# A change to a kernel

A Trainium2 kernel in raw Bass. Each change is traced through the code before it is run; then its result is given, and at the end why.

## The inputs

From the reference program:

~~~python
D_MODEL = 1024
BATCH = 1
SEQ = 256
DEPTH = 1
DEC_BATCH = 1
DEC_SEQ = 1024
PAST_LEN = 512
GRID_W = 64
HEAD_DIM = 128
N_HEADS = D_MODEL // HEAD_DIM
N_KV_HEADS = N_HEADS // 4
Q_BLOCK = 128
ROPE_THETA = 10000.0
ATTN_W = N_HEADS * HEAD_DIM
KV_W = N_KV_HEADS * HEAD_DIM
POOL_WINDOWS = (2, 4, 8, 16)
POOL_GROUPS = len(POOL_WINDOWS)
POOL_W = D_MODEL // 2
POOL_GC = POOL_W // POOL_GROUPS
IN_W = ATTN_W + 2 * KV_W + POOL_W + 2 * D_MODEL
N_EXP_GROUPS = 4
EXP_PER_GROUP = 4
N_EXPERTS = N_EXP_GROUPS * EXP_PER_GROUP
TOP_K = 2
D_EXPERT = 256
EPS = 1e-6
kernel_name = "hybrid_diffusion_prefix_gqa_pool_hiermoe_step"
_drawn_inputs = setup_inputs
def setup_inputs(seed: int = 0) -> dict:
    key = jax.random.key(seed)
    ks = jax.random.split(key, 26)
    f32 = jnp.float32
    nrm = lambda k, shape, s: jax.random.normal(k, shape, f32) * s
    return {
        'x_prompt': nrm(ks[0], (BATCH, SEQ, D_MODEL), 1.0),
        'x_sample': nrm(ks[1], (DEC_BATCH, DEC_SEQ, D_MODEL), 1.0),
        'cache_k': nrm(ks[2], (DEC_BATCH, DEPTH, PAST_LEN, N_KV_HEADS, HEAD_DIM), 1.0),
        'cache_v': nrm(ks[3], (DEC_BATCH, DEPTH, PAST_LEN, N_KV_HEADS, HEAD_DIM), 1.0),
        'c': nrm(ks[4], (DEC_BATCH, D_MODEL), 1.0),
        'c_ctx': nrm(ks[5], (D_MODEL,), 1.0),
        'norm1_g': 1.0 + nrm(ks[6], (DEPTH, D_MODEL), 0.02),
        'norm2_g': 1.0 + nrm(ks[7], (DEPTH, D_MODEL), 0.02),
        'w_ada': nrm(ks[8], (DEPTH, D_MODEL, 6 * D_MODEL), 0.5 * D_MODEL ** -0.5),
        'b_ada': nrm(ks[9], (DEPTH, 6 * D_MODEL), 0.02),
        'w_in': nrm(ks[10], (DEPTH, D_MODEL, IN_W), D_MODEL ** -0.5),
        'q_norm_g': 1.0 + nrm(ks[11], (DEPTH, HEAD_DIM), 0.02),
        'k_norm_g': 1.0 + nrm(ks[12], (DEPTH, HEAD_DIM), 0.02),
        'w_pool': nrm(ks[13], (DEPTH, POOL_GROUPS, POOL_GC, POOL_GC), POOL_GC ** -0.5),
        'pool_scale': 1.0 + nrm(ks[14], (DEPTH, POOL_W), 0.02),
        'w_branch_a': nrm(ks[15], (DEPTH, ATTN_W, D_MODEL), ATTN_W ** -0.5),
        'w_branch_b': nrm(ks[16], (DEPTH, POOL_W, D_MODEL), POOL_W ** -0.5),
        'w_out': nrm(ks[17], (DEPTH, D_MODEL, D_MODEL), D_MODEL ** -0.5),
        'w_router_group': nrm(ks[18], (DEPTH, D_MODEL, N_EXP_GROUPS), D_MODEL ** -0.5),
        'w_router_expert': nrm(ks[19], (DEPTH, D_MODEL, N_EXPERTS), D_MODEL ** -0.5),
        'w_exp_gate': nrm(ks[20], (DEPTH, N_EXPERTS, D_MODEL, D_EXPERT), D_MODEL ** -0.5),
        'w_exp_up': nrm(ks[21], (DEPTH, N_EXPERTS, D_MODEL, D_EXPERT), D_MODEL ** -0.5),
        'w_exp_down': nrm(ks[22], (DEPTH, N_EXPERTS, D_EXPERT, D_MODEL), D_EXPERT ** -0.5),
        'final_norm_g': 1.0 + nrm(ks[23], (D_MODEL,), 0.02),
    }
def setup_inputs(seed=0):
    import zlib
    import numpy as np
    out = dict(_drawn_inputs(seed))
    spreads = {}
    factors = {'cache_k': 8.0,
     'cache_v': 8.0,
     'norm1_g': 2.887,
     'norm2_g': 5.567,
     'q_norm_g': 8.0,
     'k_norm_g': 3.092,
     'pool_scale': 8.0,
     'final_norm_g': 2.902}
    for name, (base, spread) in spreads.items():
        noise = np.random.default_rng([zlib.crc32(name.encode()), seed]).standard_normal(out[name].shape)
        drawn = base * np.exp(spread * noise) if base else spread * noise
        out[name] = __import__('jax').numpy.asarray(drawn.astype(out[name].dtype))
    for name, factor in factors.items():
        out[name] = (out[name] * factor).astype(out[name].dtype)
    return out
~~~

## The kernel

This version passes the check below. Parts that the changes do not touch are left out, as marked.

~~~python
from collections import namedtuple
from contextlib import ExitStack
import numpy as np
import concourse.bass as bass
from concourse import mybir
ALU = mybir.AluOpType
ACT = mybir.ActivationFunctionType
AX = mybir.AxisListType
F32 = mybir.dt.float32
F32R = mybir.dt.float32r
I32 = mybir.dt.int32
P = 128
D = 1024
CTX, LAT, PAST = 256, 1024, 512
TOK = CTX + LAT
TILES = TOK // P
CTX_TILES = CTX // P
KC = D // P
# ... lines 19 to 23 left out
EG, EPG, NE, FE = 4, 4, 16, 256
NR = EG + NE
# ... lines 26 to 29 left out
N_ADA = 6 * D // PAIR
# ... lines 31 to 36 left out
HOME = 2
HOMES = HOME * NE
WHOLE = float(3 << 22)
SPARE = max(min(k * -(-(TOK - HOME * P) // P), (2 * TOK - (HOME * P - P + 1) * k) // P) for k in range(1, NE + 1))
SLOTS = HOMES + SPARE
# ... lines 42 to 54 left out
def build(nc, io, last_block=99):
    with ExitStack() as ctx:
# ... lines 57 to 65 left out
        RA, RHL, RKV, RW, RS, RC = 0, 40 * KB, 120 * KB, 176 * KB, 200 * KB, 205 * KB
        psum = ctx.enter_context(nc.psum_tensor("psum", [P, 4096], F32))
# ... lines 68 to 72 left out
        ident = small("ident", [P, P])
# ... lines 74 to 82 left out
        ssq = small("ssq", [P, TILES])
        rstd = small("rstd", [P, TILES])
        rt = small("rt", [P, TILES])
# ... lines 86 to 95 left out
        xt = at("xt", [P, TILES, D], F32, RA)
# ... lines 97 to 106 left out
        sq_junk = at("sq_junk", [P, D], F32, RHL)
# ... lines 108 to 118 left out
        sq = [at(f"sq{j}", [P, TOK], F32, RKV + (40 + 5 * j) * KB) for j in range(2)]
# ... lines 120 to 133 left out
        for n in ("eps_r x_ss rs_used consts rope wpool_in icnt_in x_sq x_scaled xT_ps xT_outa xT_outd c_in c_sig c_silu fa_mm fa_rows fa_turn fa_mods ada_mm0 ada_mm1 ada_rows0 ada_rows1 ada_turn mods_r0 mods_r1 ada_in0 ada_in1 "
                  "mods_b h_raw h_hi_r h_lo_r w_in0 w_hi0 w_hi1 w_lo0 w_lo1 mm0 mm1 ps_free0 ps_free1 pad0 xp_in xp_used "
                  "d_done gate_r0 gate_r1 gate_st0 gate_st1 py_ps py_out py_st sq_r0 sq_r1 ss_mm rt_sq rt_r rs_mm rs_out q_raw q_sin q_cos q_fin "
                  "k_fin k_hi k_lo kout0 kout1 v_raw vout0 vout1 v_ps v_out_a v_out_d ck_in cache_in cache_hi cache_lo dve_c "
                  "s_q s_scored s_neg_max s_exped s_normed s_turned s_out_a s_out_d s_pv s_pv_out late_raw").split():
# ... lines 139 to 144 left out
        def pass_wait(pool):
            pool.sem_inc(passed, 1)
# ... lines 147 to 160 left out
        with nc.Block() as block:
            @block.sync
            def _(sp):
                sp.dma_start(cc[:], io["cvec"]).then_inc(s["c_in"], 16)
                for t in range(TILES):
                    sp.dma_start(xt[:, t, :], io["x"][t]).then_inc(x_in[t], 16)
                    if t == 0:
                        sp.dma_start(ident[:], io["ident"]).then_inc(s["consts"], 16)
# ... lines 169 to 210 left out
                for c in range(4):
                    sp.wait_ge(s["py_out"], 3 * (c + 1))
                    sp.dma_start(io["poolT"][c], sq[c % 2][:]).then_inc(s["py_st"], 16)
# ... lines 214 to 240 left out
            def _(pe):
                def turn_x(t):
# ... lines 243 to 248 left out
                    for k in range(KC):
                        o = (t % X_BUFS) * 1024 + k * P
                        mm = pe.transpose(psum[:, o:o + P], xt[:, t, k * P:(k + 1) * P], ident[:])
# ... lines 252 to 343 left out
                def sums(n, j):
                    pe.wait_ge(s[f"sq_r{j}"], n + 1)
                    for t in range(TILES):
                        a = par_sets[j] + TOK + t
                        mm = pe.matmul(psum[:, a:a + 96], sq[j][:, t * P:(t + 1) * P], ones[:, 0:96], start=True, stop=True)
                    mm.then_inc(s["ss_mm"], 1)
                def spread(n, j):
                    pe.wait_ge(s["rt_r"], 2 * n + j + 1)
                    pe.wait_ge(s["rs_out"], 2 * (2 * n + j))
                    for t in range(TILES):
                        a = par_sets[j] + TOK + t * P if t < CTX_TILES else AUX[0] + (t - CTX_TILES) * P
                        mm = pe.transpose(psum[:, a:a + P], rt[:, t:t + 1].broadcast_to([P, P]), ident[:])
# ... lines 356 to 363 left out
                def turn_v(n):
# ... lines 365 to 369 left out
                    for r in range(w // P):
                        mm = pe.transpose(psum[:, o + r * P:o + (r + 1) * P], vraw[j][:, g + r * P:g + (r + 1) * P], ident[:])
# ... lines 372 to 386 left out
                def short_turn(z):
# ... lines 388 to 396 left out
                    for c in range(2):
                        for h in range(GRP):
                            o = turned_at(z, c) + h * P
                            mm = pe.transpose(psum[:, o:o + P], sprob[:, h, c * P:(c + 1) * P], ident[:])
# ... lines 401 to 420 left out
            def _(act):
# ... lines 422 to 428 left out
                for t in range(TILES):
# ... lines 430 to 432 left out
                    nc.scalar.activation(sq_junk[:], xt[:, t, :], ACT.Square, accum_out=ssq[:, t:t + 1]).then_inc(s["x_ss"], 1)
                    if t % 2:
                        act.wait_ge(s["x_ss"], t + 1)
                        h = slice(t - 1, t + 1)
                        nc.scalar.activation(rstd[:, h], ssq[:, h], ACT.Sqrt, bias=eps[:], scale=1.0 / D).then_inc(s["x_sq"], 1)
# ... lines 438 to 442 left out
                def split(n, j):
                    act.wait_ge(s["w_in0"], 16 * (n + 1))
                    act.wait_ge(s[f"mm{j}"], n)
                    nc.scalar.copy(w_hi[j][:], w_raw[:, :, j * P:(j + 1) * P]).then_inc(s[f"w_hi{j}"], 1)
                split(0, 0)
                split(0, 1)
# ... lines 449 to 451 left out
                for n in range(XP_PAIRS):
                    for j in range(2):
                        split(n + 1, j)
# ... lines 455 to 462 left out
                        act.sem_inc(s[f"ps_free{j}"], 1)
                with act.Fori(0, GATE_PAIRS) as i:
                    for j in range(2):
# ... lines 466 to 469 left out
                        act.sem_inc(s[f"ps_free{j}"], 1)
                        split(i + G0 + 1, j)
                for c in range(4):
                    for q, (g, w) in enumerate(GROUPS):
# ... lines 474 to 477 left out
                        nc.scalar.mul(sq[c % 2][:, g:g + w], psum[:, AUX[n % 2]:AUX[n % 2] + w],
                                      vecs[:, 66 + c:67 + c]).then_inc(s["py_out"], 1)
                def square(n, j):
# ... lines 481 to 485 left out
                    nc.scalar.activation(sq[j][:], psum[:, par_sets[j]:par_sets[j] + TOK], ACT.Square).then_inc(s[f"sq_r{j}"], 1)
                def root(n, j):
                    act.wait_ge(s["ss_mm"], 2 * n + j + 1)
                    act.wait_ge(s["rs_mm"], 2 * n + j)
                    nc.scalar.activation(rt[:], psum[:, par_sets[j] + TOK:par_sets[j] + TOK + TILES], ACT.Sqrt,
# ... lines 491 to 496 left out
                with act.Fori(0, Q_PAIRS) as i:
                    for j in range(2):
                        square(i, j)
                        split(i + Q0 + 1, j)
                        root(i, j)
                for j in range(2):
                    square(4, j)
                    split(V0, j)
# ... lines 505 to 508 left out
                def v_rows(j):
# ... lines 510 to 515 left out
                    act.sem_inc(s[f"ps_free{j}"], 1)
# ... lines 517 to 519 left out
                def short_exp(z):
                    act.wait_ge(s["s_neg_max"], z + 1)
                    act.wait_ge(s["s_turned"], 2 * z)
                    for g in range(GRP):
                        nc.scalar.activation(sprob[:, g, :], psum[:, AUX[0] + CTX * g:AUX[0] + CTX * (g + 1)], ACT.Exp,
                                             bias=short_nmax[:, g:g + 1], scale=SCALE, accum_out=short_sum[:, g:g + 1]).then_inc(s["s_exped"], 1)
# ... lines 526 to 538 left out
                split(L0, 0)
# ... lines 540 to 544 left out
                split(L0, 1)
# ... lines 546 to 566 left out
            def _(pool):
                def split(n, j):
                    pool.wait_ge(s[f"w_hi{j}"], n + 1)
                    nc.gpsimd.tensor_tensor(w_lo[j][:], w_raw[:, :, j * P:(j + 1) * P], w_hi[j][:], ALU.subtract).then_inc(s[f"w_lo{j}"], 1)
                split(0, 0)
                split(0, 1)
                for n in range(1, G0 + 1):
                    split(n, 0)
                    split(n, 1)
                with pool.Fori(0, GATE_PAIRS) as i:
                    split(i + G0 + 1, 0)
                    split(i + G0 + 1, 1)
                with pool.Fori(0, Q_PAIRS) as i:
                    for j in range(2):
                        split(i + Q0 + 1, j)
# ... lines 582 to 584 left out
                for j in range(2):
                    split(V0, j)
                    if j:
                        split(L0, 0)
# ... lines 589 to 593 left out
                split(L0, 1)
# ... lines 595 to 610 left out
            def _(dve):
                own = Tally(dve, s["dve_c"])
                def inverse(r, a, t):
# ... lines 614 to 616 left out
                    own.step(nc.vector.tensor_scalar(t, t, -0.5, 1.5, ALU.mult, ALU.add))
# ... lines 618 to 620 left out
                dve.sem_inc(s["eps_r"], 1)
# ... lines 622 to 627 left out
                own.step(nc.vector.reduce_sum(sel[:], ident[:].rearrange("p (j r) -> p r j", r=QUAD), AX.X))
                dve.sem_inc(s["c_silu"], 1)
# ... lines 630 to 635 left out
                def turned_mods(c):
                    m = mods[:, c, :]
                    return nc.vector.tensor_tensor(m, psum[:, AUX[1]:AUX[1] + 4].rearrange("p (m q) -> p m q", m=2),
                                                   vecs[:, c].unsqueeze(2).broadcast_to([P, 2, 2]), ALU.add)
# ... lines 640 to 644 left out
                def first_mods(i):
# ... lines 646 to 648 left out
                    dve.sem_inc(s["fa_mods"], 1)
                    if i % 2:
                        a = slice(c - KC, c - KC + 2)
                        own.step(nc.vector.tensor_scalar(m1[:, a, :], mods[:, c:c + 2, :], 1.0, None, ALU.add))
                        own.step(nc.vector.tensor_tensor(m1[:, a, :], m1[:, a, :], vecs[:, 48 + c - KC:50 + c - KC].unsqueeze(2).broadcast_to([P, 2, 2]), ALU.mult))
                def modulate(k):
                    for q, (g, w) in enumerate(STREAMS):
                        v = xnT[:, k, g:g + w]
                        ins = nc.vector.tensor_scalar(v, v, m1[:, k, q:q + 1], mods[:, k, q:q + 1], ALU.mult, ALU.add)
# ... lines 658 to 663 left out
                for t in range(0, TILES, 2):
                    h = slice(t, t + 2)
                    dve.wait_ge(s["x_sq"], t // 2 + 1)
                    own.step(nc.vector.tensor_scalar(nsq[:, h], ssq[:, h], 1.0 / D, EPS, ALU.mult, ALU.add))
                    inverse(rstd[:, h], nsq[:, h], ntmp[:, h])
                    for u in (t, t + 1):
                        nc.vector.tensor_scalar(xt[:, u, :], xt[:, u, :], rstd[:, u:u + 1], None, ALU.mult).then_inc(s["x_scaled"], 1)
# ... lines 671 to 688 left out
                def norm_gain(m, a, g):
                    own.step(nc.vector.tensor_scalar(m[:], mods[:, a:a + KC, :], 1.0, None, ALU.add))
# ... lines 691 to 694 left out
                def loop_mods(n, j):
                    dve.wait_ge(s["ada_turn"], 2 * (n - 4) + j + 1)
                    own.step(turned_mods(bass.ds(4 * n + 2 * j, 2)))
                    dve.sem_inc(s[f"mods_r{j}"], 1)
# ... lines 699 to 704 left out
                dve.sem_inc(s["ada_rows1"], 1)
                dve.sem_inc(s["mods_r1"], 1)
                for c in range(4):
# ... lines 708 to 711 left out
                    own.step(nc.vector.tensor_tensor(win[0][:, 1:XPW], src[:, 0:XPW - 1], src[:, 1:XPW], ALU.add))
                    src, sh = win[0], 1
                    for d in range(c):
                        dst = win[(d + 1) % 2]
                        lo, hi = lo + sh, hi - sh
                        own.step(nc.vector.tensor_tensor(dst[:, lo:hi], src[:, lo - sh:hi - sh], src[:, lo + sh:hi + sh], ALU.add))
# ... lines 718 to 724 left out
                    dve.sem_inc(s["xp_used"], 1)
# ... lines 726 to 728 left out
                    dve.sem_inc(s["d_done"], 1)
# ... lines 730 to 739 left out
                dve.sem_inc(s["mods_b"], 1)
                def norm_rope(n, j, dst_all, dst_parts):
                    dve.wait_ge(s["rt_sq"], 2 * n + j + 1)
                    own.step(nc.vector.tensor_scalar(nsq[:], psum[:, par_sets[j] + TOK:par_sets[j] + TOK + TILES], 1.0 / HD, EPS,
                                                     ALU.mult, ALU.add))
                    inverse(rt[:], nsq[:], ntmp[:])
                    dve.sem_inc(s["rt_r"], 1)
# ... lines 747 to 750 left out
                    dve.sem_inc(s[f"ps_free{j}"], 1)
                    dve.sem_inc(s["rs_used"], 1)
                    dve.sem_inc(s["q_raw"], 1)
# ... lines 754 to 756 left out
                    dve.sem_inc(s["q_sin"], 1)
                    dve.wait_ge(s["q_cos"], 2 * n + j + 1)
                    own.step(nc.vector.tensor_tensor(dst_parts(0, P), dst_parts(0, P), rtmp[:], ALU.add))
# ... lines 760 to 763 left out
                with dve.Fori(0, Q_PAIRS) as i:
                    own.enter(i, 24)
                    for j in range(2):
# ... lines 767 to 769 left out
                        dve.sem_inc(s["q_fin"], 1)
                    own.leave(Q_PAIRS)
                for j in range(2):
                    norm_rope(4, j, kraw[j][:], lambda a, b: kraw[j][a:b, CTX:TOK])
                    dve.sem_inc(s["k_fin"], 1)
# ... lines 775 to 823 left out
        wo_hi = [at(f"wo_hi{k}", [P, D], F32R, RKV + 4 * k * KB) for k in range(KC)]
        WO_AT = [RKV + (32 + 4 * k) * KB for k in range(6)] + [RW, RW + 4 * KB]
        wo_raw = [at(f"wo_raw{k}", [P, D], F32, WO_AT[k]) for k in range(KC)]
        wo_lo = [at(f"wo_lo{k}", [P, D], F32R, WO_AT[k]) for k in range(KC)]
        mh = [at(f"mh{j}", [P, KC, P], F32R, A_AT[j]) for j in range(2)]
        ml = [at(f"ml{j}", [P, KC, P], F32R, A_AT[j] + 4 * KB) for j in range(2)]
        x1 = at("x1", [P, TILES, D], F32, RHL)
        gt1_row, m2_row, sh2_row = ([at(f"{n}{q}", [P, KC, P], F32, RHL + (o + 4 * q) * KB) for q in range(2)]
                                    for n, o in (("gt1_row", 40), ("m2_row", 48), ("sh2_row", 56)))
        h2 = [at(f"h2_{j}", [P, D], F32, RHL + (64 + 4 * j) * KB) for j in range(2)]
# ... lines 834 to 842 left out
        for n in ("b_hi b_lo a_hi a_lo wo_hi wo_lo at_hi at_lo pl_hi pl_lo rows_ps rows_r rows_st mmB mmA b_out a_out a_in0 a_in1 ga_in merged last "
                  "mh ml mmO o_gated o_x1 sq rt turned x1T logit cst_ps consts wr w_scaled casts h2 h2_st0 h2_st1").split():
# ... lines 845 to 867 left out
        for n in ("q_hi_r q_lo_r scored neg_max exped turned0 turned1 turned2 t_hi0 t_hi1 t_hi2 t_lo0 t_lo1 t_lo2 "
                  "pv_unit pv_out dve_c fill zero v_hi v_lo inv spread row").split():
            s["a_" + n] = sem("b2_" + n)
        for n in "gate0 gate1 st".split():
# ... lines 872 to 916 left out
        either = routed("either", [P, TILES, NE], F32R)
        place = routed("place", [P, TILES, NE])
        rsum = routed("rsum", [P, TILES])
        count = routed("count", [P, NE])
        fills = routed("fills", [P, NE, TILES])
        n_tiles, ends, starts = (routed(n, [P, NE]) for n in ("n_tiles", "ends", "starts"))
        sums = routed("sums", [P, NE, NE])
        past = routed("past", [P, SPARE, NE])
        owner = routed("owner", [P, SPARE])
        beyond = routed("beyond", [P, TILES, NE])
# ... lines 927 to 942 left out
        wrow = kept("wrow", [P, SPARE], I32)
# ... lines 944 to 953 left out
        for n in "g_max e_sum e_dif e_w mask ranks onehot ids_ps weights_ps x_row dve_c".split():
# ... lines 955 to 958 left out
        dn_hi = [at(f"dn_hi{q}", [P, 2, D], F32R, RKV + (32 + 8 * q) * KB) for q in range(2)]
        dn_raw = [at(f"dn_raw{q}", [P, 2, D], F32, RKV + (48 + 8 * q) * KB) for q in range(2)]
        dn_lo = [at(f"dn_lo{q}", [P, 2, D], F32R, RKV + (48 + 8 * q) * KB) for q in range(2)]
        xg = [at(f"xg{j}", [P, D], F32, RA + (32 + 4 * j) * KB) for j in range(2)]
# ... lines 963 to 965 left out
        yst = [at(f"yst{j}", [P, D], F32, RHL + (40 + 4 * j) * KB) for j in range(2)]
# ... lines 967 to 974 left out
        w_dn = io["w_dn"].rearrange("(e p) (k n) -> e p k n", p=P, n=D)
        XT_PS, GU_PS, HT_PS, Y_PS = 0, (1024, 1536), 2048, 3072
        GU_FIRST = 6
        for n in ("pool_c xg0 xg1 turned x_hi x_lo gu_in0 gu_in1 dn_in0 dn_in1 gu_hi0 gu_hi1 gu_lo0 gu_lo1 gu_lp0 gu_lp1 dn_hi0 dn_hi1 "
                  "dn_lo0 dn_lo1 gu sig hid_s hid hid_turned hid_hi hid_lo down y_a y_d y_st0 y_st1").split():
            s["e_" + n] = sem("b5_" + n)
        for n in "rows final all".split():
            s["f_" + n] = sem("b6_" + n)
        for n in "pool_c in turned xT gu sig hid_s hid hid_turned hidT down y y_st".split():
            s["o_" + n] = sem("b5b_" + n)
        def over_steps(eng, step):
            with eng.Fori(0, NE // 2 - 1) as i:
                for r in range(4):
                    step(i, r)
            for r, more in enumerate((2, 2, 1, 0)):
                step(NE // 2 - 1, r, more)
        LG, SHIFT, RANKS, COUNTS, IDS, WEIGHTS = 3072, 3584, 0, 512, 1024, 1536
        TURN = 2048
        with nc.Block() as block:
            @block.sync
            def _(sp):
# ... lines 996 to 1005 left out
                for t in range(TILES + 2):
                    sp.dma_start(io["y_sum"][t * P:(t + 1) * P, :], stage[:, 0:D]).then_inc(s["a_fill"], 16)
# ... lines 1008 to 1032 left out
                def load_x(t):
                    sp.dma_start(x1[:, t, :], io["x"][t]).then_inc(landed[t], 16)
# ... lines 1035 to 1094 left out
            def _(pe):
# ... lines 1096 to 1130 left out
                def block_(x, g):
                    if g == 0:
                        pe.wait_ge(s["a_exped"], 4 * x.u + 4)
                    for c in chunks(x, g):
                        b = c % 3
                        pe.wait_ge(s[f"a_t_lo{b}"], uses(x, g))
                        for h in range(GRP):
                            o = TP + 512 * b + h * P
                            k = keys_at(h, c // 4) + c % 4 * P
                            mm = pe.transpose(psum[:, o:o + P], prob[x.par][:, h, k:k + P], ident[:])
# ... lines 1141 to 1143 left out
                def tail(x):
# ... lines 1145 to 1149 left out
                    for h in range(GRP):
                        o = SPREAD + h * P
                        mm = pe.transpose(psum[:, o:o + P], einv[:, x.par, h:h + 1].broadcast_to([P, P]), ident[:])
# ... lines 1153 to 1182 left out
                pe.transpose(psum[0:12 * KC, LG:LG + P], mods[:].rearrange("p c q -> p (c q)"), ident[:])
                pe.transpose(psum[0:2 * KC, LG + P:LG + 2 * P], m2[:].rearrange("p c q -> p (c q)"), ident[:]).then_inc(s["m_rows_ps"], 1)
# ... lines 1185 to 1203 left out
                def turn(t):
                    pe.wait_ge(s["m_o_x1"], t + 1)
                    pe.wait_ge(s["m_x1T"], t)
                    for k in range(KC):
                        mm = pe.transpose(psum[:, TURN + k * P:TURN + (k + 1) * P], x1[:, t, k * P:(k + 1) * P], ident[:])
# ... lines 1209 to 1261 left out
                n = TILES * NE
                m = either[:].rearrange("p t e -> p (t e)")
                pe.matmul(psum[:, RANKS:RANKS + n], before_r[:], m, start=True, stop=False)
                for d in range(1, TILES):
                    mm = pe.matmul(psum[:, RANKS + d * NE:RANKS + n], ones_r[:], m[:, 0:n - d * NE], start=False, stop=(d == TILES - 1))
# ... lines 1267 to 1278 left out
            def _(act):
                def head(x, g):
# ... lines 1281 to 1285 left out
                    nc.scalar.activation(prob[x.par][:, g, 0:x.keys], psum[:, scores_at(x, g):scores_at(x, g) + x.keys], ACT.Exp, bias=nmax[:, x.par, g:g + 1],
                                         scale=SCALE, accum_out=esum[:, x.par, g:g + 1]).then_inc(s["a_exped"], 1)
# ... lines 1288 to 1311 left out
                def prologue():
                    act.sem_inc(s["a_row"], 1)
# ... lines 1314 to 1376 left out
                for t in range(TILES):
# ... lines 1378 to 1381 left out
                    nc.scalar.activation(h2[t % 2][:], x1[:, t, :], ACT.Square, accum_out=ssq[:, t:t + 1]).then_inc(s["m_sq"], 1)
                    act.wait_ge(s["m_sq"], t + 1)
                    nc.scalar.activation(rstd[:, t:t + 1], ssq[:, t:t + 1], ACT.Sqrt, bias=eps[:], scale=1.0 / D).then_inc(s["m_rt"], 1)
                    act.wait_ge(s["m_turned"], t + 1)
                    act.wait_ge(s["m_logit"], t)
                    nc.scalar.copy(x1T[:].rearrange("p k n -> p (k n)"), psum[:, TURN:TURN + D]).then_inc(s["m_x1T"], 1)
# ... lines 1388 to 1395 left out
            def _(pool):
                def split(x, w=None):
                    if not isinstance(x.u, int) or x.u > 1:
                        pool.wait_ge(s["a_scored"], 12 * x.u - 12)
                    if w:
                        pool.wait_ge(s["a_t_lo1"], uses(w, 1) + 1)
                    q = qT[:, x.kv * GRP:(x.kv + 1) * GRP, bass.ds(x.tok, P)]
                    pass_wait(pool)
                    nc.gpsimd.tensor_copy(q_hi[x.par][:], q).then_inc(s["a_q_hi_r"], 1)
                    pool.wait_ge(s["a_q_hi_r"], x.u + 1)
                    if w:
                        pool.wait_ge(s["a_t_lo1"], uses(w, 2) + 1)
                    pass_wait(pool)
                    nc.gpsimd.tensor_tensor(q_lo[x.par][:], q, q_hi[x.par][:], ALU.subtract).then_inc(s["a_q_lo_r"], 1)
                def step(w, x, n, second=False):
                    if n is not None:
                        split(n, w)
                def merge_weights():
                    nc.gpsimd.memset(stage[:, 0:D], 0.0).then_inc(s["a_zero"], 1)
                pool.wait_ge(s["a_q_hi_r"], 1)
                pool.wait_ge(s["a_q_lo_r"], 1)
                over_units(pool, lambda: split(units[1]), step, lambda x: None, merge_weights=merge_weights)
# ... lines 1418 to 1424 left out
            def _(dve):
# ... lines 1426 to 1495 left out
                dve.sem_inc(s["a_pv_out"], 1)
# ... lines 1497 to 1530 left out
                def gated(c, g, w):
                    v = stage[:, g:g + w]
                    own.step(tt(v, v, psum[:, par_sets[c % 2] + g:par_sets[c % 2] + g + w], ALU.mult))
                    return tt(merged[:, c, g:g + w], merged[:, c, g:g + w], v, ALU.add)
                for c in range(KC - 1):
# ... lines 1536 to 1541 left out
                    dve.sem_inc(s["m_a_out"], 1)
                    tt(merged[:, c, :], merged[:, c, :], stage[:], ALU.add).then_inc(s["m_merged"], 1)
# ... lines 1544 to 1550 left out
                for g, w in GROUPS:
                    gated(KC - 1, g, w).then_inc(s["m_last"], 1)
# ... lines 1553 to 1558 left out
                def add_out(t):
# ... lines 1560 to 1564 left out
                    own.step(tt(h2[t % 2][:], psum[:, o:o + D], gt1_row[q][:].rearrange(rows), ALU.mult))
                    dve.sem_inc(s["m_o_gated"], 1)
                    dve.wait_ge(landed[t], X_IN[t])
                    tt(x1[:, t, :], x1[:, t, :], h2[t % 2][:], ALU.add).then_inc(s["m_o_x1"], 1)
                def inverse_root(t):
                    r, a, b = rstd[:, t:t + 1], nsq[:, t:t + 1], ntmp[:, t:t + 1]
                    dve.wait_ge(s["m_rt"], t + 1)
                    own.step(ts(a, ssq[:, t:t + 1], 1.0 / D, EPS, ALU.mult, ALU.add))
# ... lines 1573 to 1575 left out
                    own.step(ts(b, b, -0.5, 1.5, ALU.mult, ALU.add))
                    own.step(tt(r, r, b, ALU.mult))
                def modulate(t):
# ... lines 1579 to 1581 left out
                    own.step(nc.vector.scalar_tensor_tensor(h2[t % 2][:], x1[:, t, :], rstd[:, t:t + 1], m2_row[q][:].rearrange(rows), ALU.mult, ALU.mult))
                    tt(h2[t % 2][:], h2[t % 2][:], sh2_row[q][:].rearrange(rows), ALU.add).then_inc(s["m_h2"], 1)
# ... lines 1584 to 1593 left out
                own.step(tt(logits[:], psum[:, LG:LG + TILES * NR].rearrange("p (t n) -> p t n", n=NR), rstd[:].unsqueeze(2).broadcast_to([P, TILES, NR]), ALU.mult))
                for q, (a, b) in enumerate(((0, CTX_TILES), (CTX_TILES, TILES))):
                    own.step(tt(logits[:, a:b, :], logits[:, a:b, :], shift_logit[:, q:q + 1, :].broadcast_to([P, b - a, NR]), ALU.add))
# ... lines 1597 to 1608 left out
                dve.sem_inc(s["r_g_max"], 1)
# ... lines 1610 to 1614 left out
                own.step(ts(rest[:], pick[0][:], -1.0, 1.0, ALU.mult, ALU.add))
                own.step(tt(rest[:], rest[:], e_in[:], ALU.mult))
                own.step(ts(e_in[:], pick[0][:], -3.0e38, None, ALU.mult))
                own.step(tt(rest[:], rest[:], e_in[:], ALU.add))
                first_max(pick[1], eeq, rest[:], v2[:])
                own.step(tt(v2[:], v2[:], v1[:], ALU.subtract))
                dve.sem_inc(s["r_e_dif"], 1)
                for c in range(2):
                    own.step(tt(chosen[c][:].rearrange("p t e g -> p t g e"), gsel[:].unsqueeze(3).broadcast_to(g44), pick[c][:].unsqueeze(2).broadcast_to(g44), ALU.mult))
                own.step(tt(either[:], chosen[0][:].rearrange("p t e g -> p t (e g)"), chosen[1][:].rearrange("p t e g -> p t (e g)"), ALU.add))
                dve.sem_inc(s["r_mask"], 1)
# ... lines 1626 to 1629 left out
                own.step(ts(v1[:], wexp[:], 1.0, None, ALU.add))
# ... lines 1631 to 1637 left out
                own.step(nc.vector.reduce_sum(count[:], psum[:, COUNTS:COUNTS + TILES * NE].rearrange("p (t e) -> p e t", e=NE), AX.X))
                own.step(tt(fills[:], count[:].unsqueeze(2).broadcast_to([P, NE, TILES]),
                            tabs["tile0"].unsqueeze(1).broadcast_to([P, NE, TILES]), ALU.is_gt))
                own.step(nc.vector.reduce_sum(n_tiles[:], fills[:], AX.X))
                own.step(tt(sums[:], tabs["upto"].rearrange("p (e f) -> p e f", f=NE), n_tiles[:].unsqueeze(1).broadcast_to([P, NE, NE]), ALU.mult))
                own.step(nc.vector.reduce_sum(ends[:], sums[:], AX.X))
                own.step(tt(starts[:], ends[:], n_tiles[:], ALU.subtract))
                te = [P, TILES, NE]
                rank = psum[:, RANKS:RANKS + TILES * NE].rearrange("p (t e) -> p t e", e=NE)
                own.step(ts(starts[:], starts[:], float(P), float(P * (HOMES - HOME)), ALU.mult, ALU.add))
# ... lines 1648 to 1650 left out
                own.step(tt(place[:], rank, tabs["home"].unsqueeze(1).broadcast_to(te), ALU.add))
                own.step(tt(place[:], place[:], beyond[:], ALU.add))
# ... lines 1653 to 1658 left out
                own.step(ts(posA[:], flat, 1.0 / P, -(P - 1) / (2.0 * P), ALU.mult, ALU.add))
                own.step(ts(posA[:], posA[:], WHOLE, None, ALU.add))
                own.step(ts(posA[:], posA[:], -WHOLE, None, ALU.add))
                own.step(nc.vector.scalar_tensor_tensor(posB[:], posA[:], -float(P), flat, ALU.mult, ALU.add))
# ... lines 1663 to 1668 left out
                own.step(tt(hotW[:, :, 0, :], above[:], w_hi_top[:].unsqueeze(2).broadcast_to(ab), ALU.mult))
                tt(hotW[:, :, 1, :], above[:], w_lo_top[:].unsqueeze(2).broadcast_to(ab), ALU.mult).then_inc(s["r_onehot"], 1)
                dve.wait_ge(s["r_ids_ps"], 1)
                own.step(ts(ids[:], psum[:, IDS:IDS + SLOTS], -1.0, 0.0, ALU.add, ALU.max))
                for j in range(2):
                    nc.vector.tensor_copy(x_row[j][:], ids[:, j:j + 1]).then_inc(s["r_x_row"], 1)
                own.step(tt(past[:], tabs["slot"][:, 0:SPARE].unsqueeze(2).broadcast_to([P, SPARE, NE]),
                            ends[:].unsqueeze(1).broadcast_to([P, SPARE, NE]), ALU.is_ge))
                own.step(nc.vector.reduce_sum(owner[:], past[:], AX.X))
                own.step(ts(owner[:], owner[:], float(NE - 1), float(P), ALU.min, ALU.mult))
                own.step(tt(owner[:], owner[:], tabs["row"].broadcast_to([P, SPARE]), ALU.add))
                own.step(nc.vector.tensor_copy(wrow[:], owner[:]))
                own.step(nc.vector.tensor_copy(n_spare[:], ends[:, NE - 1:NE]))
                own.step(nc.vector.tensor_copy(id_sum[:], psum[:, IDS:IDS + SLOTS]))
                own.step(nc.vector.scalar_tensor_tensor(trash[:], id_sum[:], 0.0, tabs["trash"], ALU.is_equal, ALU.mult))
                own.step(nc.vector.scalar_tensor_tensor(out_ids[:], id_sum[:], -1.0, trash[:], ALU.add, ALU.add))
                dve.wait_ge(s["r_weights_ps"], 1)
                own.step(nc.vector.tensor_copy(w_slot[:], psum[:, WEIGHTS:WEIGHTS + SLOTS]))
                own.step(tt(w_slot[:], w_slot[:], psum[:, WEIGHTS + SLOTS:WEIGHTS + 2 * SLOTS], ALU.add))
        def if_spare(eng, body):
            n = eng.value_load(n_spare[0:1, 0:1], min_val=0, max_val=SPARE)
            with eng.If(n > 0):
                body()
# ... lines 1692 to 1699 stand in the diff
                def load_gu(i, q):
                    sp.wait_ge(s["e_gu"], 4 * i + 2 * q - 2)
                    sp.dma_start(gu_raw[q][:], w_gu[bass.ds(2 * i + q, 1)].rearrange("o p k n -> p (o k) n")).then_inc(s[f"e_gu_in{q}"], 16)
                def load_dn(i, q):
                    sp.wait_ge(s["e_down"], 4 * i + 2 * q - 2)
                    sp.dma_start(dn_raw[q][:], w_dn[bass.ds(2 * i + q, 1)].rearrange("o p k n -> p (o k) n")).then_inc(s[f"e_dn_in{q}"], 16)
                sp.wait_ge(s["e_xg1"], 16)
                for q in range(2):
                    sp.dma_start(dn_raw[q][:], w_dn[q:q + 1].rearrange("o p k n -> p (o k) n")).then_inc(s[f"e_dn_in{q}"], 16)
                for q in range(2):
                    sp.dma_start(gt2_row[q][:], row_of("gt2", q)).then_inc(s["f_rows"], 16)
                with sp.Fori(0, NE // 2 - 1) as i:
                    for q in range(2):
                        load_gu(i + 1, q)
                        load_dn(i + 1, q)
                sp.wait_ge(s["f_all"], 1)
                for t in range(TILES):
                    sp.dma_start(y[t][:], io["y_sum"][t * P:(t + 1) * P, :]).then_inc(landed[t], 16)
                    if t == 1:
                        sp.dma_start(final_g[:], io["final_g"].broadcast_to([P, D])).then_inc(s["f_final"], 16)
                for t in range(TILES):
                    sp.wait_ge(s["f_normed"], t + 1)
                    sp.dma_start(io["y"][t * P:(t + 1) * P, :], x1[:, t, :]).then_inc(s["f_st"], 16)
                sp.wait_ge(s["f_st"], 16 * TILES)
            @block.gpsimd
            def _(pool):
# ... lines 1726 to 1731 left out
                def add_y(i, r):
                    a, j = 4 * i + r, r % 2
                    pool.wait_ge(s["e_y_a"], a + 1)
                    pool.wait_ge(s["e_y_d"], a + 1)
                    own.step(nc.gpsimd.tensor_copy(y_row[j][:], out_ids[:, bass.ds(a, 1)]))
                    pass_wait(pool)
                    nc.gpsimd.indirect_dma_start(io["y_sum"], bass.IndirectOffsetOnAxis(y_row[j][:], 0), yst[j][:], None,
                                                 compute_op=ALU.add).then_inc(s[f"e_y_st{j}"], 16)
# ... lines 1740 to 1742 left out
                with pool.Fori(0, NE // 2 - 1) as i:
# ... lines 1744 to 1748 left out
                    own.leave(NE // 2 - 1)
                for r in range(4):
                    add_y(NE // 2 - 1, r)
                for j in range(2):
                    pool.wait_ge(s[f"e_y_st{j}"], 16 * NE)
                own = Tally(pool, s["o_pool_c"])
                def body():
                    with pool.Fori(0, SPARE) as i:
# ... lines 1757 to 1765 left out
                        pool.wait_ge(s["o_y"], i + 1)
                        pass_wait(pool)
                        nc.gpsimd.indirect_dma_start(io["y_sum"], bass.IndirectOffsetOnAxis(y_row[0][:], 0), yst[0][:], None,
                                                     compute_op=ALU.add).then_inc(s["o_y_st"], 16)
                        pool.wait_ge(s["o_y_st"], 16 * i + 16)
                        own.leave(SPARE)
                pool.wait_ge(s["e_y_a"], 2 * NE)
                pool.wait_ge(s["e_y_d"], 2 * NE)
                if_spare(pool, body)
                pool.sem_inc(s["f_all"], 1)
            @block.tensor
            def _(pe):
                def turn(i, r):
# ... lines 1779 to 1781 left out
                    for k in range(KC):
                        mm = pe.transpose(psum[:, XT_PS + k * P:XT_PS + (k + 1) * P], xg[j][:, k * P:(k + 1) * P], ident[:])
# ... lines 1784 to 1803 left out
                def turn_hidden(i, r):
# ... lines 1805 to 1807 left out
                    for c in range(2):
                        mm = pe.transpose(psum[:, HT_PS + c * P:HT_PS + (c + 1) * P], hid[j][:, c * P:(c + 1) * P], ident[:])
                    mm.then_inc(s["e_hid_turned"], 1)
                def down(i, r):
# ... lines 1812 to 1815 left out
                    pe.wait_ge(s["e_y_a"], a)
                    pe.wait_ge(s["e_y_d"], a)
# ... lines 1818 to 1830 left out
                        turn(i + (r + 2) // 4, (r + 2) % 4)
                    down(i, r)
                turn(0, 0)
                gate_up(0, 0, between=lambda: turn(0, 1))
                over_steps(pe, step)
                def body():
                    with pe.Fori(0, SPARE) as i:
                        pe.wait_ge(s["o_in"], 48 * i + 48)
                        for k in range(KC):
                            mm = pe.transpose(psum[:, XT_PS + k * P:XT_PS + (k + 1) * P], xg[0][:, k * P:(k + 1) * P], ident[:])
                        mm.then_inc(s["o_turned"], 1)
                        pe.wait_ge(s["o_xT"], i + 1)
                        for k in range(KC):
                            mm = pe.matmul(psum[:, GU_PS[0]:GU_PS[0] + 2 * FE], xT[:, k, :], gu_raw[0][:, k, :], start=(k == 0), stop=(k == KC - 1))
                        mm.then_inc(s["o_gu"], 1)
                        pe.wait_ge(s["o_hid"], i + 1)
                        for c in range(2):
                            mm = pe.transpose(psum[:, HT_PS + c * P:HT_PS + (c + 1) * P], hid[0][:, c * P:(c + 1) * P], ident[:])
                        mm.then_inc(s["o_hid_turned"], 1)
                        pe.wait_ge(s["o_hidT"], i + 1)
                        for h in range(2):
                            for c in range(2):
                                mm = pe.matmul(psum[:, Y_PS + 512 * h:Y_PS + 512 * (h + 1)], hidT[:, c, :], dn_raw[0][:, c, 512 * h:512 * (h + 1)],
# ... lines 1854 to 1859 stand in the diff
                    a = 4 * i + r
                    act.wait_ge(s["e_turned"], a + 1)
                    if not isinstance(i, int) or a >= 2:
                        act.wait_ge(s["e_gu"], a - 1)
                    nc.scalar.copy(x_hi[r % 2][:].rearrange("p k n -> p (k n)"), psum[:, XT_PS:XT_PS + D]).then_inc(s["e_x_hi"], 1)
                def sigmoid(i, r):
                    i, r = i + r // 4, r % 4
                    a, j = 4 * i + r, r % 2
                    act.wait_ge(s["e_gu"], a + 1)
                    if not isinstance(i, int) or a >= 2:
                        act.wait_ge(s["e_hid"], a - 1)
                    nc.scalar.activation(sig[j][:], psum[:, GU_PS[j]:GU_PS[j] + FE], ACT.Sigmoid).then_inc(s["e_sig"], 1)
                def hidden_high(i, r):
                    act.wait_ge(s["e_hid_turned"], 4 * i + r + 1)
                    nc.scalar.copy(hid_hi[r % 2][:].rearrange("p c n -> p (c n)"), psum[:, HT_PS:HT_PS + FE]).then_inc(s["e_hid_hi"], 1)
                def y_out(i, r):
                    act.wait_ge(s["e_down"], 4 * i + r + 1)
                    act.wait_ge(s[f"e_y_st{r % 2}"], 32 * i + 16 * (r // 2))
                    nc.scalar.mul(yst[r % 2][:, 0:512], psum[:, Y_PS:Y_PS + 512], w_slot[:, bass.ds(4 * i + r, 1)]).then_inc(s["e_y_a"], 1)
                def gu_high(i, q):
                    act.wait_ge(s[f"e_gu_in{q}"], 16 * (i + 1))
                    nc.scalar.copy(gu_hi[q][:], gu_raw[q][:]).then_inc(s[f"e_gu_hi{q}"], 1)
                def dn_high(i, q):
# ... lines 1883 to 1885 left out
                    hidden_high(i, r)
                    if more > 1:
                        x_high(i + (r + 2) // 4, (r + 2) % 4)
                    if more > 0:
                        sigmoid(i, r + 1)
                    y_out(i, r)
                    if r % 2 and not isinstance(i, int):
                        gu_high(i + 1, r // 2)
                    if r % 2 == 0 and more > 1:
                        dn_high(i + (r + 2) // 4, (r + 2) // 2 % 2)
                x_high(0, 0)
                x_high(0, 1)
                dn_high(0, 0)
                gu_high(0, 1)
                sigmoid(0, 0)
                over_steps(act, step)
                def body():
                    with act.Fori(0, SPARE) as i:
                        act.wait_ge(s["o_turned"], i + 1)
                        nc.scalar.copy(xT[:].rearrange("p k n -> p (k n)"), psum[:, XT_PS:XT_PS + D]).then_inc(s["o_xT"], 1)
                        act.wait_ge(s["o_gu"], i + 1)
                        nc.scalar.activation(sig[0][:], psum[:, GU_PS[0]:GU_PS[0] + FE], ACT.Sigmoid).then_inc(s["o_sig"], 1)
                        act.wait_ge(s["o_hid_turned"], i + 1)
                        nc.scalar.copy(hidT[:].rearrange("p c n -> p (c n)"), psum[:, HT_PS:HT_PS + FE]).then_inc(s["o_hidT"], 1)
# ... lines 1910 to 1918 stand in the diff
            @block.vector
            def _(dve):
                tt = nc.vector.tensor_tensor
                def x_low(i, r):
                    dve.wait_ge(s["e_x_hi"], 4 * i + r + 1)
                    v = "p k n -> p (k n)"
                    tt(x_lo[r % 2][:].rearrange(v), psum[:, XT_PS:XT_PS + D], x_hi[r % 2][:].rearrange(v), ALU.subtract).then_inc(s["e_x_lo"], 1)
                def hidden(i, r):
                    i, r = i + r // 4, r % 4
                    a, j = 4 * i + r, r % 2
                    dve.wait_ge(s["e_sig"], a + 1)
                    tt(sig[j][:], sig[j][:], psum[:, GU_PS[j]:GU_PS[j] + FE], ALU.mult).then_inc(s["e_hid_s"], 1)
                    dve.wait_ge(s["e_hid_s"], a + 1)
                    if not isinstance(i, int) or a >= 2:
                        dve.wait_ge(s["e_hid_turned"], a - 1)
                    tt(hid[j][:], sig[j][:], psum[:, GU_PS[j] + FE:GU_PS[j] + 2 * FE], ALU.mult).then_inc(s["e_hid"], 1)
                def hidden_low(i, r):
                    dve.wait_ge(s["e_hid_hi"], 4 * i + r + 1)
                    v = "p c n -> p (c n)"
                    tt(hid_lo[r % 2][:].rearrange(v), psum[:, HT_PS:HT_PS + FE], hid_hi[r % 2][:].rearrange(v), ALU.subtract).then_inc(s["e_hid_lo"], 1)
                def y_out(i, r):
                    dve.wait_ge(s["e_down"], 4 * i + r + 1)
                    dve.wait_ge(s[f"e_y_st{r % 2}"], 32 * i + 16 * (r // 2))
                    nc.vector.tensor_scalar(yst[r % 2][:, 512:1024], psum[:, Y_PS + 512:Y_PS + 1024], w_slot[:, bass.ds(4 * i + r, 1)], None,
                                            ALU.mult).then_inc(s["e_y_d"], 1)
# ... lines 1944 to 1956 left out
                    if more > 0:
                        hidden(i, r + 1)
                    y_out(i, r)
                    if r % 2 and not isinstance(i, int):
                        gu_low(i + 1, r // 2)
                    if r == 0:
                        gu_low_rest(i, 1)
                    if r == 2 and not isinstance(i, int):
                        gu_low_rest(i + 1, 0)
                    if r % 2 == 0 and more > 1:
                        dn_low(i + (r + 2) // 4, (r + 2) // 2 % 2)
                gu_low(0, 0)
                gu_low_rest(0, 0)
                x_low(0, 0)
                x_low(0, 1)
                dn_low(0, 0)
                gu_low(0, 1)
                hidden(0, 0)
                over_steps(dve, step)
                def body():
                    with dve.Fori(0, SPARE) as i:
                        dve.wait_ge(s["o_sig"], i + 1)
                        nc.vector.tensor_tensor(sig[0][:], sig[0][:], psum[:, GU_PS[0]:GU_PS[0] + FE], ALU.mult).then_inc(s["o_hid_s"], 1)
# ... lines 1980 to 1993 stand in the diff
                    own.step(ts(a, ssq[:, t:t + 2], 1.0 / D, EPS, ALU.mult, ALU.add))
                    own.step(nc.vector.reciprocal(r, r))
                    own.step(tt(b, r, r, ALU.mult))
                    own.step(tt(b, b, a, ALU.mult))
# ... lines 1998 to 2010 stand in the diff
                        finish(t - 2)
                finish(TILES - 2)
        return {}
ROUTE_TABLES = [("desc", EG), ("before", P), ("tile0", TILES), ("upto", NE * NE), ("home", NE), ("slot", SLOTS), ("token", TILES),
                ("col", P), ("row", 1), ("trash", SLOTS)]
ROUTE_W = sum(w for _, w in ROUTE_TABLES)
def route_tables():
    p, rep = np.arange(P), lambda v: np.broadcast_to(np.asarray(v).reshape(1, -1), (P, np.size(v)))
    tabs = {
        "desc": rep(np.arange(EG, 0, -1)),
        "before": p[:, None] < p[None, :],
        "tile0": rep(np.where(np.arange(TILES) < HOME, 2 * TOK, np.arange(TILES) * P)),
        "home": rep(np.arange(NE) * HOME * P),
        "upto": rep(np.arange(NE)[None, :] <= np.arange(NE)[:, None]),
        "slot": rep(np.arange(SLOTS)),
        "token": np.arange(TILES)[None, :] * P + p[:, None] + 1,
        "col": rep(p), "row": p[:, None], "trash": TOK + 1 + p[:, None] + P * (np.arange(SLOTS)[None, :] % 2),
    }
    return np.ascontiguousarray(np.concatenate([tabs[n].astype(np.float32) for n, _ in ROUTE_TABLES], axis=1))
def rope_tables():
    t = np.arange(LAT)
    nf = HD // 4
    freq = THETA ** (-np.arange(nf, dtype=np.float32) / np.float32(nf))
# ... lines 2034 to 2046 left out
def layouts(a):
# ... lines 2048 to 2055 left out
    return {
        "x": c(np.concatenate([a["x_prompt"][0], a["x_sample"][0]]).reshape(TILES, P, D)),
# ... lines 2058 to 2060 left out
        "ident": np.eye(P, dtype=np.float32),
        "w_ada": pairs(a["w_ada"][0]), "w_in": c(w_in),
        "w_merge_a": columns(a["w_branch_a"][0]), "w_merge_b": columns(a["w_branch_b"][0]), "w_out": c(a["w_out"][0].reshape(KC, P, D)),
# ... lines 2064 to 2067 left out
        "w_gu": c(np.concatenate([a["w_exp_gate"][0], a["w_exp_up"][0]], axis=2).reshape(NE, KC, P, 2 * FE)[turns].transpose(0, 2, 1, 3).reshape(NE * P, -1)),
        "w_dn": c(a["w_exp_down"][0].reshape(NE, 2, P, D)[turns].transpose(0, 2, 1, 3).reshape(NE * P, -1)),
        "final_g": c(a["final_norm_g"][None, :]),
# ... lines 2071 to 2073 left out
def kernel(**inputs):
# ... lines 2075 to 2082 left out
    for name, shape in (("y", (TOK, D)), ("out_k", (KV, HD, CTX)), ("out_v", (KV, HD, CTX))):
        io[name] = nc.dram_tensor(name, shape, f32, kind="ExternalOutput").ap()
    for name, shape in (("gates", (2 * KC, P, TOK)), ("poolT", (4, P, TOK)), ("rows", (14 * KC, P)), ("h2d", (TOK, D)), ("y_sum", (TOK + 2 * P, D))):
# ... lines 2086 to 2089 left out
    return r["y"][:CTX].reshape(1, CTX, D), r["y"][CTX:].reshape(1, LAT, D), cache[0], cache[1]
~~~

## The check

Each version is built for the chip and then run in the instruction-level simulator with its race detector on. The run must end, and the outputs must be finite and agree with the reference within bounds. A version can fail by a data race, a semaphore race, a deadlock, NaN or inf, wrong values, a read of memory that it has not written, or a refusal by the build. The simulator fills memory that was never written with NaN and refuses most reads of bytes that still belong to an earlier tile. The race detector takes semaphore waits and drains, with what follows from them, as order. Queue order serves between TensorE's matmuls and transposes, except in the row-tile case below; on another engine it does not order a compute instruction's write after an earlier compute instruction's read, whatever the distance. It also counts as data races, when nothing orders them, two engines on one PSUM bank and 32-partition quadrant, reads included; two matmuls from different row tiles of one tiling mode into one bank and quadrant; and two Pool instructions in which different Q7 cores both read or both write the same 16 partitions, the cores being counted from each operand's start partition. A wait on an engine's compute instruction covers its earlier compute instructions. Most reads of SBUF or PSUM bytes last written under another tensor's name are refused, padding included.

## Change 1, to the kernel above

~~~diff
--- before.py
+++ after.py
@@ -1692,8 +1692,10 @@
         y = [at(f"y_{t}", [P, D], F32, RKV + 4 * t * KB) for t in range(TILES)]
         final_g = at("final_g", [P, D], F32, RA)
         junk = [at(f"junk{j}", [P, D], F32, RA + (4 + 4 * j) * KB) for j in range(2)]
-        for n in "gated sum sq rt normed st dve_c".split():
+        for n in "clear gated sum sq rt normed st dve_c".split():
             s["f_" + n] = sem("b6_" + n)
+        def total(t):
+            return psum[:, 1024 * (t % 4):1024 * (t % 4) + D]
         with nc.Block() as block:
             @block.sync
             def _(sp):
@@ -1854,6 +1856,26 @@
                                                start=(c == 0), stop=(c == 1))
                         mm.then_inc(s["o_down"], 1)
                 if_spare(pe, body)
+                def residual(t):
+                    if t >= 4:
+                        pe.wait_ge(s["f_normed"], t - 3)
+                        pe.wait_ge(s["f_sq"], t - 3)
+                    for h in (0, 512):
+                        pe.matmul(total(t)[:, h:h + 512], ident[:], x1[:, t, h:h + 512], start=True, stop=False)
+                def join(t):
+                    pe.wait_ge(s["f_gated"], t + 1)
+                    for h in (0, 512):
+                        mm = pe.matmul(total(t)[:, h:h + 512], ident[:], y[t][:, h:h + 512], start=False, stop=True)
+                    mm.then_inc(s["f_sum"], 1)
+                pe.wait_ge(s["f_clear"], 2)
+                for t in range(4):
+                    residual(t)
+                for t in range(0, TILES, 2):
+                    if t >= 4:
+                        residual(t)
+                        residual(t + 1)
+                    join(t)
+                    join(t + 1)
             @block.scalar
             def _(act):
                 def x_high(i, r):
@@ -1910,9 +1932,10 @@
                         act.wait_ge(s["o_down"], i + 1)
                         nc.scalar.mul(yst[0][:], psum[:, Y_PS:Y_PS + D], w_slot[:, bass.ds(i + HOMES, 1)]).then_inc(s["o_y"], 1)
                 if_spare(act, body)
+                act.sem_inc(s["f_clear"], 1)
                 for t in range(TILES):
                     act.wait_ge(s["f_sum"], t + 1)
-                    nc.scalar.activation(junk[t % 2][:], x1[:, t, :], ACT.Square, accum_out=ssq[:, t:t + 1]).then_inc(s["f_sq"], 1)
+                    nc.scalar.activation(junk[t % 2][:], total(t), ACT.Square, accum_out=ssq[:, t:t + 1]).then_inc(s["f_sq"], 1)
                     act.wait_ge(s["f_sq"], t + 1)
                     if t % 2:
                         nc.scalar.activation(rstd[:, t - 1:t + 1], ssq[:, t - 1:t + 1], ACT.Sqrt, bias=eps[:], scale=1.0 / D).then_inc(s["f_rt"], 1)
@@ -1980,14 +2003,12 @@
                         dve.wait_ge(s["o_hid_s"], i + 1)
                         nc.vector.tensor_tensor(hid[0][:], sig[0][:], psum[:, GU_PS[0] + FE:GU_PS[0] + 2 * FE], ALU.mult).then_inc(s["o_hid"], 1)
                 if_spare(dve, body)
+                dve.sem_inc(s["f_clear"], 1)
                 own = Tally(dve, s["f_dve_c"])
                 tt, ts = nc.vector.tensor_tensor, nc.vector.tensor_scalar
                 def gate(t):
                     dve.wait_ge(landed[t], Y_IN[t])
                     tt(y[t][:], y[t][:], gt2_row[int(t >= CTX_TILES)][:].rearrange("p k n -> p (k n)"), ALU.mult).then_inc(s["f_gated"], 1)
-                def join(t):
-                    dve.wait_ge(s["f_gated"], t + 1)
-                    tt(x1[:, t, :], x1[:, t, :], y[t][:], ALU.add).then_inc(s["f_sum"], 1)
                 def finish(t):
                     dve.wait_ge(s["f_rt"], t // 2 + 1)
                     r, a, b = rstd[:, t:t + 2], nsq[:, t:t + 2], ntmp[:, t:t + 2]
@@ -1998,13 +2019,11 @@
                     own.step(ts(b, b, -0.5, 1.5, ALU.mult, ALU.add))
                     own.step(tt(r, r, b, ALU.mult))
                     for u in (t, t + 1):
-                        nc.vector.scalar_tensor_tensor(x1[:, u, :], x1[:, u, :], rstd[:, u:u + 1], final_g[:], ALU.mult, ALU.mult).then_inc(s["f_normed"], 1)
+                        nc.vector.scalar_tensor_tensor(x1[:, u, :], total(u), rstd[:, u:u + 1], final_g[:], ALU.mult, ALU.mult).then_inc(s["f_normed"], 1)
                 dve.wait_ge(s["f_rows"], 32)
                 for t in range(0, TILES, 2):
                     gate(t)
                     gate(t + 1)
-                    join(t)
-                    join(t + 1)
                     if t == 2:
                         dve.wait_ge(s["f_final"], 16)
                     if t:
~~~

### Trace

1. The diff, hunk by hunk.
 - Final-block names: adds semaphore `f_clear` and `total(t)`, which is PSUM columns 1024*(t%4) to +1024, banks 2*(t%4) and 2*(t%4)+1.
 - TensorE: adds `residual` (ident times x1, start=True) and `join` (ident times y, start=False), with waits on `f_clear`, `f_normed`, `f_sq` and `f_gated`, and an increment of `f_sum`.
 - ScalarE: adds `act.sem_inc(s["f_clear"], 1)` after `if_spare`. Square now reads `total(t)`.
 - VectorE: adds `dve.sem_inc(s["f_clear"], 1)` and removes its `join`.
 - `finish` reads `total(u)` in place of x1 and still writes x1. The two `join` calls leave the loop.

2. Operands. `ident` and `x1` are F32, and `y[t]` is [P, D] F32. Each matmul is 128 by 128 against 128 by 512, and its output is 512 fp32, exactly one bank. F32 matmuls into `psum` already occur in the spare body (`xT` with `gu_raw[0]`). `scalar_tensor_tensor` has one PSUM tensor (`total(u)`) and one SBUF tensor (`final_g`), within the Trainium skill's PSUM page limit of one PSUM input. ident.T @ x is x, so the sum is x1 + y. The operand question closes.

3. Accumulation groups. `residual(0)` opens banks 0 and 1, `residual(1)` 2 and 3, `residual(2)` 4 and 5, `residual(3)` 6 and 7. Up to eight groups are open, but no two share a bank, so no start=True clears another group's bits. `join(t)` adds to the same two banks with start=False. It closes on the bank numbers.

4. Deadlock, first trips. TensorE issues residuals 0 to 3 once `f_clear` is 2, then `join(0)` and `join(1)`, which need `f_gated` 1 and 2 from `gate(0)` and `gate(1)`. `f_sum` reaches 2, ScalarE squares 0 and 1, and `f_rt` becomes 1. VectorE at t=2 runs `gate(2)` and `gate(3)` and then `finish(0)`, so `f_normed` becomes 2. TensorE's `join(2)` and `join(3)` need only `f_gated` 4, which is issued before that finish.
 Middle trip, t=4: `residual(4)` waits for `f_normed` 1 and `f_sq` 1, and `residual(5)` for 2 and 2. `finish(0)` supplies 2. Then `join(4)` needs `f_gated` 5 from VectorE's t=4 gates, ahead of `finish(2)`.
 Last trip, t=8: `residual(9)` waits for `f_normed` 6, given by `finish(4)` at VectorE's t=6. `join(9)` needs `f_gated` 10. The closing `finish(8)` needs `f_rt` 5, after `f_sum` 10. No cycle.

5. Does a reused slot race? `residual(4)` overwrites banks 0 and 1. Their readers are Square(0), covered by `f_sq` 1, and `finish(0)` with u=0, covered by `f_normed` 1. Both increments sit on the reading instruction, so completion is ordered. For u=1 the counts are 2 and 2. ScalarE and VectorE never read one bank together: `finish(t)` waits for `f_rt` t//2+1, and ScalarE reaches that Sqrt only after `act.wait_ge(s["f_sq"], t + 1)`.

6. x1 and y in SBUF. `finish` overwrites x1[u] after TensorE's `residual(u)` read it: `f_rt` follows `f_sum` u+1, which covers the earlier residual on TensorE, whose matmuls complete in program order. `y[t]` is read after `f_gated` t+1, attached to the gate. x1 was written under that name by `add_out`, and `yst` starts at RHL+40 KB, just beyond x1's 40 KB. `ident` is already read in this block by `turn`. These close.

7. First use of the PSUM slots. The expert loop uses XT_PS 0, GU_PS 1024 and 1536, HT_PS 2048 and Y_PS 3072 to 4095. `total(3)` is columns 3072 to 4095, banks 6 and 7, exactly Y_PS. Who reads those last? With no spare tile it is ScalarE's `y_out`, `nc.scalar.mul(yst[r % 2][:, 0:512], psum[:, Y_PS:Y_PS + 512], ...).then_inc(s["e_y_a"], 1)`, and VectorE's `tensor_scalar(... psum[:, Y_PS + 512:Y_PS + 1024] ...).then_inc(s["e_y_d"], 1)`, both at a=31. They take `e_y_a` and `e_y_d` from 31 to 32.

8. Does TensorE wait for 32? `down` waits `pe.wait_ge(s["e_y_a"], a)` and the same for `e_y_d`; at a=31 that is 31. The pool waits for `2 * NE` = 32, but TensorE does not wait on the pool before `residual(3)`. `f_gated` depends on the loads after `f_all`, but `residual(3)` precedes the first `join`. Only `pe.wait_ge(s["f_clear"], 2)` remains.

9. Does `f_clear` prove those reads finished? After `y_out` at r=3, `more` is 0: the printed ScalarE and VectorE step lines add no wait after it, and then come `if_spare` and `sem_inc`. Neither engine waits on its own `e_y_a` or `e_y_d`. The Trainium skill's PSUM page states that sequencer instructions wait only for prior instructions to be dispatched, so a standalone increment is not a completion signal and belongs on the producing instruction or a drain. The `value_load` and `If` in between are not shown to drain anything. On VectorE the printed convention is a counted `own.step` before a `dve.sem_inc`, as in `own.step(turned_mods(...))` and then `mods_r`; these two new increments lack that.

10. With spare tiles the outcome is similar. The last ScalarE instruction is `nc.scalar.mul(yst[0][:], psum[:, Y_PS:Y_PS + D], ...)` with `o_y`. The pool waits for `o_y`, while ScalarE itself goes to `sem_inc` and TensorE never waits on `o_y`. On VectorE the last multiply into `hid[0]` is covered through `o_hid`.

11. Could elapsed time save it? `residual(3)` is behind six matmuls, so in practice the read may have ended. But the check takes semaphore waits and drains as order, not distance. The phrase that a wait on an engine's compute instruction covers its earlier compute instructions would close this only if the bare increment counted as one that completes in the engine's order; the PSUM page says it does not.

12. Other banks at the hand-over. The XT, GU and HT reads by ScalarE and VectorE feed instructions TensorE has waited on: `down(31)` consumes the hidden halves, and the printed `sigmoid`/`hidden` precede `hid`, which TensorE turns. So only banks 6 and 7 are exposed. For `f_clear` itself, the value 2 needs both single increments, so no ambiguous wait arises.

13. Weighing. Loop counts, slot reuse, arithmetic and operand legality hold. The one open order is `residual(3)` writing banks 6 and 7 against the last `y_out` reads, guarded only by sequencer increments with no preceding completion wait. It exists on every route and is met at the first four residuals. The forecast is a data race on PSUM, with the reservation that the detector may credit the bare increment, or the branch, with covering earlier instructions.

Verdict before the run: it fails with a data race (chance of passing: 36 in 100).

### Result

The version failed with a data race.

~~~text
PsumBankConflict: PSUM bank conflict (core 0): PE WRITE(psum) and the earlier Activation READ(psum) both use PSUM bank 6, partitions 0-31, and nothing orders them: the earlier instruction is Activation instruction #699 and engine PE is only synchronized with Activation instructions through #698.
Prior Instruction I-10164 : ACT Activation wait:S[b5_y_st1]>=240 out=[dt.float32@yst1_3284_set:[[1024, 128], [1, 512]]] in=[dt.float32@psum_set+3072:[[4096, 128], [1, 512]], 0, dt.float32@w_slot_3262_set+31:[[48, 128], [1, 1]], 0] func=ActivationFunctionType.Identity  update:S[b5_y_a]++1
Current Instruction I-9955 :  PE Matmult out=[dt.float32@psum_set+3072:[[4096, 128], [1, 512]]] in=[dt.float32@x1_3179_set+3072:[[10240, 128], [1, 512]], dt.float32@ident_49_set:[[128, 128], [1, 128]]] start_tensor_calc=True stop_tensor_calc=False tile_size=(128, 128) tile_position=(0, 0) 
~~~

## Trying a fix

Step 9 found this fault: Activation #699 is ScalarE's final `y_out` (`w_slot` +31, `b5_y_st1` >= 240 = 32*7 + 16), reading bank 6 at column 3072. `f_clear` orders TensorE's `residual(3)` only through #698. VectorE's bank 7 read and step 10's `o_y` route share the slip.

~~~diff
--- before.py
+++ after.py
@@ -1932,5 +1932,7 @@
                         act.wait_ge(s["o_down"], i + 1)
                         nc.scalar.mul(yst[0][:], psum[:, Y_PS:Y_PS + D], w_slot[:, bass.ds(i + HOMES, 1)]).then_inc(s["o_y"], 1)
+                    act.wait_ge(s["o_y"], SPARE)
                 if_spare(act, body)
+                act.wait_ge(s["e_y_a"], 2 * NE)
                 act.sem_inc(s["f_clear"], 1)
                 for t in range(TILES):
@@ -2004,4 +2006,5 @@
                         nc.vector.tensor_tensor(hid[0][:], sig[0][:], psum[:, GU_PS[0] + FE:GU_PS[0] + 2 * FE], ALU.mult).then_inc(s["o_hid"], 1)
                 if_spare(dve, body)
+                dve.wait_ge(s["e_y_d"], 2 * NE)
                 dve.sem_inc(s["f_clear"], 1)
                 own = Tally(dve, s["f_dve_c"])
~~~

Each engine now sees its last `y_out` complete before adding to `f_clear`: the counts reach 2 * NE = 32 at a=31. On the spare route `o_y` reaches SPARE after the full loop, and that wait is skipped with the loop. The increments precede their waits on the same engine, so no cycle appears. The remaining risk is a second fault in the four-slot rotation, but its `f_normed` and `f_sq` counts hold for both readers. Chance of passing: 88 in 100.

The patched version passed the check.

The pass supports the order for the reported pair; it was not run on a chip. It is a cure, keeping the TensorE sums. But `f_clear` holds residuals 0 to 2 as well, though only `total(3)` shares columns with `Y_PS`: residuals 0 to 2 can no longer run beside the last `y_out`. On the spare route `o_xT` would close the reported pair, so the `o_y` wait was likely not exercised. "`f_clear` orders" is unsupported: the message credits #698 to no semaphore.

## Why change 1 failed

The deciding rule is from the Trainium skill's PSUM page: a sequencer increment follows dispatch, not completion, so an increment proves a read finished when it is attached to that read or follows a wait on it. Before the change `join` summed `x1` and `y` in SBUF, and TensorE had nothing to issue after the spare body; within the loop, `down`'s waits on `e_y_a` and `e_y_d` guarded `Y_PS`.

On a chip nothing orders the pair either. The PSUM page says overlap raises `PSUM_COLLISION` and mostly corrupts the read; whether the six earlier matmuls outlast it is timing, not run.

The trace in hindsight. Steps 8 and 9 decided it, and they hold: TensorE held only 31 of 32, and the bare increment proved nothing.

The result settles step 13's reservation: the detector did not credit the branch or the increment. Step 13's "It exists on every route" is too wide for the last `y_out` reads: on the spare route TensorE's waits on `o_xT` and `o_hid` cover them, and the open read there is the `mul` of step 10 that increments `o_y`. The bank 7 pair with VectorE and the spare-tile ScalarE pair of step 10 were not reported; the patched version orders both, by `e_y_d` 32 and by `o_y`, each waited for on the reading engine before its `f_clear`. No run tested those two waits alone.

Steps 4 and 5 (waits, slot reuse) are supported by the patched version, which keeps that code. Step 12 leaned partly on left-out lines of the x and hidden steps; the lines after `y_out` that step 9 rests on are printed.

To carry over. When a change reuses PSUM banks across a phase boundary, check that the writer's waits cover the last reads, directly or through another engine: by an increment attached to the last read or to a later compute instruction of the reading engine, with the full count, by one on a drain, or by one issued after the engine waited for its own last read; a bare `sem_inc` behind the read is not completion.
